# A change to a kernel

A Trainium2 kernel in raw Bass. Each change is traced through the code before it is run; then its result is given, and at the end why.

## The inputs

From the reference program:

~~~python
D_MODEL = 1024
BATCH = 1
SEQ = 512
DEPTH = 2
N_A_LAYERS = DEPTH // 2
N_B_LAYERS = DEPTH - N_A_LAYERS
HEAD_DIM = 64
RWKV_HEADS = D_MODEL // HEAD_DIM
D_DECAY_LORA = max(32, int(round(1.8 * D_MODEL ** 0.5 / 32)) * 32)
D_AAA_LORA = max(32, int(round(1.8 * D_MODEL ** 0.5 / 32)) * 32)
D_MV_LORA = max(32, int(round(1.3 * D_MODEL ** 0.5 / 32)) * 32)
D_GATE_LORA = max(32, int(round(0.6 * D_MODEL ** 0.8 / 32)) * 32)
GN_EPS = 64e-5
N_Q_HEADS = D_MODEL // HEAD_DIM
N_KV_HEADS = 2
GROUP = N_Q_HEADS // N_KV_HEADS
WINDOW = 128
BLOCK = WINDOW
FFN_DIM = 4 * D_MODEL
RMS_EPS = 1e-6
DEPTH_2 = 1
CTX_LEN = 256
GRID_W = 64
RET_W = D_MODEL // 2
RET_HEADS = 4
RET_HEAD_DIM = RET_W // RET_HEADS
FOURIER_W = D_MODEL - RET_W
FOURIER_GROUPS = 4
FOURIER_GROUP_DIM = FOURIER_W // FOURIER_GROUPS
MIX_W = RET_W + FOURIER_W
IN_W = 4 * RET_W + FOURIER_W
D_FF = ((8 * D_MODEL // 3 + 127) // 128) * 128
CONV_WIDTH = 3
CHUNK = 128
ROPE_BASE = 10000.0
NORM_EPS = 1e-6
def setup_inputs(seed=0):
    out = dict(first_inputs(seed))
    for name, value in second_inputs(seed + 1).items():
        if name != "x":
            out[name + "_2"] = value
    return out
def setup_inputs(seed=0):
    import zlib
    import numpy as np
    out = dict(_drawn_inputs(seed))
    spreads = {}
    factors = {'a_w1': 8.0,
     'a_w2': 8.0,
     'a_gn_g': 5.183,
     'a_gn_b': 4.317,
     'kv_norm': 8.0,
     'k_gain': 8.0,
     'b_q_gain': 8.0,
     'b_sinks': 96.64,
     'b_ada_2': 2.683,
     'g_mix_pre_2': 2.745,
     'g_mix_post_2': 17.422,
     'g_ffn_pre_2': 3.058,
     'g_ffn_post_2': 17.031,
     'conv_b_2': 25.625}
    for name, (base, spread) in spreads.items():
        noise = np.random.default_rng([zlib.crc32(name.encode()), seed]).standard_normal(out[name].shape)
        drawn = base * np.exp(spread * noise) if base else spread * noise
        out[name] = __import__('jax').numpy.asarray(drawn.astype(out[name].dtype))
    for name, factor in factors.items():
        out[name] = (out[name] * factor).astype(out[name].dtype)
    return out
~~~

## The kernel

This version passes the check below. Parts that the changes do not touch are left out, as marked.

~~~python
import math
from contextlib import ExitStack, contextmanager
import numpy as np
import concourse.bass as bass
from concourse import mybir
F32 = mybir.dt.float32
F32R = mybir.dt.float32r
ALU = mybir.AluOpType
ACT = mybir.ActivationFunctionType
AX = mybir.AxisListType
P = 128
C = 1024
CB = C // P
T = 512
TB = T // P
HEADS = 16
HD = 64
# ... lines 18 to 20 left out
CTX = 256
# ... lines 22 to 28 left out
HC = 64
NCH = T // HC
COLS = {}
def _columns():
    at = 0
    for name, n in (
        ("ln_mix0", 8), ("ln_mix1", 8), ("ln_mlp0", 8), ("ln_mlp1", 8), ("mu", 48), ("a0", 8),
# ... lines 36 to 42 stand in the diff
    return at
N_COLS = _columns()
# ... lines 45 to 47 left out
def constants():
# ... lines 49 to 64 left out
    for cb in range(CB):
        sel[i, cb, 2 * cb + i // 64] = 1.0
    selt = np.zeros((P, CB * P), np.float32)
    selt[:HEADS] = sel.transpose(2, 1, 0).reshape(HEADS, CB * P)
    seg, col = np.arange(2 * (HC + 1))[None, :] // (HC + 1), np.arange(2 * (HC + 1))[None, :] % (HC + 1)
    tri = (t // HC == seg) * ((t % HC < col) * 1.0 - (t % HC < HC // 2))
# ... lines 71 to 77 stand in the diff
    pos = np.arange(T, dtype=np.float64)
    n_freq = P // 4
    freqs = 10000.0 ** (-np.arange(n_freq, dtype=np.float32) / n_freq)
# ... lines 81 to 98 left out
        self.sem, self.name, self.book, self.n = sem, name, book, 0
        self.first, self.marks = 0, None
    def step(self, *marks):
        self.n += 1
        for m in marks:
            self.book[self.name, m] = self.n
            if self.marks is not None:
                self.marks.append(m)
        return 1
    def at(self, what, loop=None, ago=0):
        v = what if isinstance(what, int) else self.book[self.name, what] if "built" in self.book else self.book.get((self.name, what), 1)
        if loop is None:
            return v
        per = self.book.get((self.name, "per turn", loop.name), 1)
        return loop.i * per + (v - ago * per if (self.name, what) in self.book or isinstance(what, int) else 1)
    def begin(self):
        self.first, self.marks = self.n, []
# ... lines 116 to 128 left out
def program(nc, t, out, book):
    ctx = ExitStack()
    with ctx:
        KB = 1024
        base = 16640
        def at(name, kb, shape, dt=F32):
            return nc.alloc_sbuf_tensor_at(name, [P] + list(shape), dt, offset=base + int(kb * KB))
        slab = ctx.enter_context(nc.sbuf_tensor("slab", [P, (229368 - base) // 4 - 8], F32))
        vec = at("vec", 0, [N_COLS])
        sqs = at("sqs", 2, [N_SQ * P])
        sel = at("sel", 10, [CB, HEADS])
# ... lines 140 to 145 stand in the diff
        wlo = [at(f"wlo{s}", 48 + 4 * s, [1024], F32R) for s in range(SLOTS)]
        A0 = 64
        def sq(name):
            return sqs[:, SQ_AT[name] * P:(SQ_AT[name] + 1) * P]
        def col(name, j=0):
            return vec[:, COLS[name] + j:COLS[name] + j + 1]
        PB = [ctx.enter_context(nc.psum_tensor(f"bank{i}", [P, 512], F32)) for i in range(8)]
        def sem(name):
            return ctx.enter_context(nc.semaphore(name))
        STEP = {}
# ... lines 156 to 166 left out
        def turns(eng, owner, name, n, units):
            mine = [s for s in STEP.values() if s.owner == owner]
            for s in mine:
                s.begin()
            with eng.Fori(0, n) as i:
                yield Loop(name, i, units)
            for s in mine:
                s.end(name, n, units)
        w_raw = [sem(f"w_raw{s}") for s in range(SLOTS)]
        w_hi, w_lo = sem("w_hi"), sem("w_lo")
        phase = sem("phase")
        in_c, in_k, in_v, in_tri = sem("in_c"), sem("in_k"), sem("in_v"), sem("in_tri")
        in_ctx, rc_out, rc_in = sem("in_ctx"), sem("rc_out"), sem("rc_in")
# ... lines 180 to 183 left out
        def phase_done(who):
            phases[who] += 1
            return 4 * phases[who]
        def turn(v, loop):
            return v if loop is None else loop.i * loop.units + v
        lin, x_sum = STEP["pe_lin"], STEP["dve_mlp"]
        def used(u, loop):
            if loop is not None and u < loop.first:
                return lin.at(("used", u + loop.units), loop, ago=1)
            return lin.at(("used", u), loop)
# ... lines 194 to 198 left out
        def x_done(stage, m):
            key = ("x", stage, m)
            return x_sum.at(("last", key) if ("dve_mlp", ("last", key)) in book else key)
        kdup, in_a, in_t = sem("kdup"), sem("in_a"), sem("in_t")
        in_mod = [sem(f"in_mod{i}") for i in range(4)]
        UR, UWO, UM0 = 0, 24, 32
        UKV = UM0 + 64
        UQ = UKV + 4
        UBO = UQ + 8
        UM1 = UBO + 8
        UCTX = UM1 + 64
        UIN = UCTX + 8
# ... lines 211 to 258 left out
        inh, inl = lambda8("inh", 64, F32R), lambda8("inl", 80, F32R)
        TG = [at(f"TG{p}", 96 + 2 * p, [T]) for p in range(2)]
        TV = [at(f"TV{p}", 100 + 2 * p, [T]) for p in range(2)]
        G2, X = lambda8("G2", 160), lambda8("X", 176)
        hidh, hidl = lambda8("hidh", 96, F32R), lambda8("hidl", 112, F32R)
# ... lines 264 to 271 left out
        QF = lambda8("QF", 144)
        BAND = at("BAND", 160, [3, 2 * P])
        S1 = [at(f"S1_{i}", 128 + 2 * i, [T]) for i in range(3)]
# ... lines 275 to 284 left out
        CX = at("CX", 144, [CB, CTX])
        chh, chl = at("chh", 128, [CB, CTX], F32R), at("chl", 136, [CB, CTX], F32R)
        RC = at("RC", 152, [CTX])
        CT = [at(f"CT{i}", 153 + i, [CTX]) for i in range(2)]
# ... lines 289 to 313 left out
        CWT = [at(f"CWT{i}", 200 + 0.125 * i, [4, 2, 2]) for i in range(2)]
# ... lines 315 to 366 left out
        rsp = nc.dram_tensor("rc_spill", (P, CTX), F32).ap()
# ... lines 368 to 372 left out
        def _(sp):
# ... lines 374 to 418 left out
                    sp.wait_ge(dmo.sem, dmo.at(("sum", tag, k - 4), lp))
# ... lines 420 to 422 left out
                    sp.wait_ge(dmo.sem, turn_before(dmo, lambda g: ("sum", g, k + 4), tag, lp))
                sp.dma_start(ADW[k % 4][:], t["w_ada_2"][k * P:(k + 1) * P, bass.ds(n * AC, AC)]).then_inc(in_mod[k % 4], 16)
            def load_turn(layer, u0, tag, n, lp):
                for j in range(8):
                    load(u0 + j, t["mlp_w1"][layer, j * P:(j + 1) * P, bass.ds(n * 1024, 1024)], loop=lp)
                    if layer == 1 and j >= 2:
                        load_modulation(j - 2, tag, n, lp)
                for j in range(8):
# ... lines 431 to 443 stand in the diff
                     dst=lambda r: r[:, 0:512].rearrange("p (a n) -> p a n", a=2))
            sp.dma_start(CPOS[:], t["k_cpos"]).then_inc(in_a, 16)
            sp.dma_start(BAND[:], t["k_band"]).then_inc(in_c, 16)
            for j in range(8):
                load(UQ + j, rows(t["b_wq"], j))
# ... lines 449 to 458 stand in the diff
                load(UIN + j, rows(t["w_in_2"], j))
            sp.wait_ge(lin.sem, lin.at(("used", UCTX + 7)))
            for dst, name in ((COS[:], "k_cos"), (SIN[:], "k_sin"), (RAMP[:], "k_ramp"), (AFT[:], "k_after"), (BEF[:], "k_before"),
# ... lines 462 to 465 left out
            for j in range(4):
                load(UIN + 16 + j, t["w_in_2"][2 * j * P:(2 * j + 2) * P, 2048:2560].rearrange("(a p) n -> p a n", p=P),
                     dst=lambda r: r[:].rearrange("p (a n) -> p a n", a=2))
# ... lines 469 to 484 left out
        def _(act):
# ... lines 486 to 497 left out
                        act.wait_ge(pn.sem, pn.at(("sum", name, kb - 2)))
                    act.activation(SQT[kb % 2][:, :n], xb(kb), ACT.Square).then_inc(an.sem, an.step(("sq", name, kb)))
                act.wait_ge(pn.sem, pn.at(("sum", name, CB - 1)))
                act.activation(RS[:, :n], PB[0][:, :n], ACT.Sqrt, scale=1.0 / C, bias=small[:, 0:1]).then_inc(an.sem, an.step(("root", name)))
            act.wait_ge(STEP["dve_norm"].sem, STEP["dve_norm"].at("eps"))
# ... lines 503 to 508 left out
                    act.wait_ge(STEP["dve_norm"].sem, STEP["dve_norm"].at(("h", kb)))
                else:
                    act.wait_ge(pl.sem, pl.at(("used", n - CB)))
# ... lines 512 to 522 left out
                    act.wait_ge(dm.sem, dm.at(("lo", v - NR)))
# ... lines 524 to 528 left out
                act.activation(xmh[v % NR][:], XM[v % NR][:], ACT.Copy).then_inc(am.sem, am.step(("hi", v)))
# ... lines 530 to 561 left out
                    act.wait_ge(lin.sem, lin.at(("bank", v // 8, m)))
                    act.activation((K_, R, V)[p][:, 4 * half + m, :], PB[m][:], ACT.Copy).then_inc(aprep.sem, aprep.step(("taken", v // 8, m)))
            def squares(cb):
                act.wait_ge(aprep.sem, aprep.at(("taken", cb // 4, cb % 4)))
# ... lines 566 to 640 left out
            act.activation(KNI[0:HEADS, :], PB[4][0:HEADS, :], ACT.Sqrt, scale=1.0 / HD, bias=small[0:HEADS, 1:2]).then_inc(ag.sem, ag.step("root"))
            for cb in range(CB):
                act.wait_ge(STEP["pool_gn"].sem, STEP["pool_gn"].at(("o", cb)))
                act.activation(inh[:, cb, :], TV[cb % 2][:], ACT.Copy).then_inc(ag.sem, ag.step(("hi", cb)))
            act.drain().then_inc(phase, 1)
            act.wait_ge(phase, phase_done("act"))
            amlp, akv, aat = STEP["act_mlp"], STEP["act_kv"], STEP["act_att"]
            dmlp = STEP["dve_mlp"]
            def split_run(u0, n, loop=None):
                for u in range(u0, u0 + n):
                    split_hi(u + 3, loop)
            def gained_hi(name, dst, gain, kb):
                act.activation(dst[:, kb, :], X[:, kb, :], ACT.Copy, scale=col(gain, kb)).then_inc(an.sem, an.step(("hi", name, kb)))
            def square_of(name, kb, block_):
                if kb >= 4:
                    act.wait_ge(pn.sem, pn.at(("sum", name, kb - 4)))
                act.activation(SQ4[kb % 4][:], block_, ACT.Square).then_inc(an.sem, an.step(("sq", name, kb)))
            def root_of(name, bank):
                act.wait_ge(pn.sem, pn.at(("sum", name, CB - 1)))
# ... lines 660 to 694 stand in the diff
            for kb in range(3):
                gained_hi("q", hidh, "ln_mix1", kb)
            split_run(UKV + 1, 3)
# ... lines 698 to 721 left out
            pa, da = STEP["pe_att"], STEP["dve_att"]
            NT = 32
            for i in range(NT + 5):
                if i < NT:
                    act.wait_ge(da.sem, da.at(("nm", i)))
                    st = small[:, 2 + 16 * (i % 4):]
# ... lines 728 to 734 stand in the diff
                    act.wait_ge(pa.sem, pa.at(("tr", k)))
# ... lines 736 to 738 left out
                if i >= 4 and (i - 4) % 2 == 1 and i - 4 < NT:
                    k = i - 4
                    pr_ = k // 2
                    cb, nn = divmod(pr_, 2)
# ... lines 743 to 747 left out
            dad, drt, dff = (STEP["dve_" + n] for n in ("ada", "ret", "ffn"))
# ... lines 749 to 752 left out
            act.activation(LT[1][:, 0:8], LT[1][:, 0:8], ACT.Exp, scale=-1.0).then_inc(aad.sem, aad.step("eabs"))
            split_run(UBO, 8)
# ... lines 755 to 765 stand in the diff
                        ready(kb)
                    if kb >= 2:
                        act.wait_ge(pn.sem, pn.at(("sum", name, kb - 2)))
# ... lines 769 to 776 stand in the diff
                if kb == 3:
                    split_run(UCTX, 1)
            split_run(UCTX + 1, 3)
# ... lines 780 to 789 left out
                act.wait_ge(lin.sem, lin.at(("bank", "ctx", 2 * tb + 1)))
# ... lines 791 to 793 left out
                act.activation(VC[tb][:], PB[2 * tb + 1][:], ACT.Copy).then_inc(art.sem, art.step(("kv", tb)))
# ... lines 795 to 802 left out
                act.wait_ge(lin.sem, lin.at(("bank", "g", m)))
# ... lines 804 to 816 left out
                act.activation(inh[:, 4 + g, :], PB[2 + g % 2][:], ACT.Copy).then_inc(af.sem, af.step(("hi", g)))
# ... lines 818 to 833 left out
                    act.wait_ge(prt.sem, prt.at(("sum", h - 1)))
                act.activation(TQ[0][:], PB[4 + h % 2][:], ACT.Square).then_inc(art.sem, art.step(("sq", h)))
                if h >= 2:
                    act.wait_ge(drt.sem, drt.at(("lo", h - 2)))
                act.activation(RET[h % 2][:], PB[4 + h % 2][:], ACT.Copy).then_inc(art.sem, art.step(("o", h)))
                act.wait_ge(prt.sem, prt.at(("sum", h)))
                if h >= 1:
                    act.wait_ge(drt.sem, drt.at(("n", h - 1)))
                act.activation(RR[:], PB[6][:], ACT.Sqrt, scale=1.0 / P, bias=small[:, 0:1]).then_inc(art.sem, art.step(("root", h)))
                act.wait_ge(drt.sem, drt.at(("ret", h)))
                act.activation(inh[:, h, :], RET[h % 2][:], ACT.Copy).then_inc(art.sem, art.step(("hi", h)))
# ... lines 845 to 862 left out
                        act.wait_ge(lin.sem, lin.at(("bank", name, q, 2 * j + hf), loop))
# ... lines 864 to 877 left out
        def _(dve):
# ... lines 879 to 884 left out
                dve.wait_ge(an.sem, an.at(("root", name)))
# ... lines 886 to 921 left out
                dve.tensor_tensor(xml[v % NR][:], XM[v % NR][:], xmh[v % NR][:].bitcast(F32), ALU.subtract).then_inc(dm.sem, dm.step(("lo", v)))
# ... lines 923 to 932 left out
                dve.wait_ge(aprep.sem, aprep.at(("taken", cb // 4, cb % 4)))
# ... lines 934 to 954 left out
                dve.wait_ge(aprep.sem, aprep.at(("taken", 2 + cb // 4, cb % 4)))
# ... lines 956 to 1051 left out
            dve.wait_ge(ag.sem, ag.at("root"))
# ... lines 1053 to 1055 left out
                dve.wait_ge(ag.sem, ag.at(("hi", cb)))
                dve.tensor_tensor(inl[:, cb, :], TV[cb % 2][:], inh[:, cb, :].bitcast(F32), ALU.subtract).then_inc(dg.sem, dg.step(("lo", cb)))
# ... lines 1058 to 1061 left out
                    dve.wait_ge(dg.sem, dg.at(("lo", cb - 2)))
# ... lines 1063 to 1073 left out
            dve.drain().then_inc(phase, 1)
            dve.wait_ge(phase, phase_done("dve"))
# ... lines 1076 to 1094 stand in the diff
                    nm = name + tag
                    def hidden_lo(m):
                        dve.wait_ge(amlp.sem, amlp.at(("hh", nm, m), lp))
                        dve.wait_ge(STEP["pool_mlp"].sem, STEP["pool_mlp"].at(("hs", nm, m), lp))
                        dve.tensor_tensor(hidl[:, m, :], HS[m % 4][:], hidh[:, m, :].bitcast(F32), ALU.subtract).then_inc(dmlp.sem, dmlp.step(("hl", nm, m)))
                    def modulation_sum(k):
                        past = {"a": 0, "b": 32, "c": 96}[tag] + 16 * (k // 4 + 1)
                        dve.wait_ge(in_mod[k % 4], past if lp is None else lp.i * 32 + past)
                        for v in range(2):
                            w, c_, acc = ADW[k % 4][:, 0:AX_ if v else AC], LT[0][:, 8 * v + k:8 * v + k + 1], ADS[v][:]
                            if k == 0:
                                dve.tensor_scalar(acc, w, c_, None, ALU.mult).then_inc(dmo.sem, dmo.step(("sum", tag, v, k), ("sum", tag, k)))
                            else:
# ... lines 1108 to 1114 stand in the diff
                        dve.wait_ge(lin.sem, lin.at(("bank", nm + "up", m), lp))
                        if m >= 4:
                            dve.wait_ge(amlp.sem, amlp.at(("hh", nm, m - 4), lp))
                            dve.wait_ge(STEP["pool_mlp"].sem, STEP["pool_mlp"].at(("hs", nm, m - 4), lp))
                        dve.scalar_tensor_tensor(HR[m % 4][:], PB[m][:], 0.0, RS[:], ALU.max, ALU.mult).then_inc(dmlp.sem, dmlp.step(("r", nm, m)))
                        if layer == 1 and m == 3:
                            dve.wait_ge(pad.sem, pad.at(("columns", tag), lp))
                            cols = PB[0][:, 0:24].rearrange("p (a b) -> p a b", b=2)
                            to = lambda n, at0: slice(at0 + n * {"a": 0, "c": 3}[tag], at0 + n * {"a": 0, "c": 3}[tag] + n) if lp is None else bass.ds(lp.i * n + n + at0, n)
                            dve.tensor_copy(adac[:, to(4, 0), :], cols[:, 0:4, :]).then_inc(dmo.sem, dmo.step())
                            dve.tensor_copy(adac[:, to(8, 16), 0:1], cols[:, 4:12, 0:1]).then_inc(dmo.sem, dmo.step(("columns", tag)))
                        if m >= 2:
# ... lines 1127 to 1149 stand in the diff
            split_run(UKV + 1, 3)
            dve.wait_ge(dn.sem, k)
            dve.wait_ge(lin.sem, lin.at(("bank", "kv", 0)))
            dve.tensor_tensor(KF[:], PB[1][:], RS[:], ALU.mult).then_inc(dk.sem, dk.step("kf"))
            dve.wait_ge(lin.sem, lin.at(("bank", "kv", 1)))
# ... lines 1155 to 1162 left out
            for m in range(CB):
                dve.wait_ge(lin.sem, lin.at(("bank", "q", m)))
# ... lines 1165 to 1173 stand in the diff
            pa = STEP["pe_att"]
            NT = 32
            for i in range(NT + 5):
                if i < NT:
                    h, nn = 2 * (i // 4) + i % 2, (i // 2) % 2
                    st = small[:, 2 + 16 * (i % 4):]
# ... lines 1180 to 1196 stand in the diff
                    dve.wait_ge(aat.sem, aat.at(("exp", k)))
                    dve.tensor_tensor(st[:, 6:8], st[:, 2:4], st[:, 4:6], ALU.add).then_inc(da.sem, da.step())
# ... lines 1199 to 1203 left out
                    for b in range(2):
                        pb = S1[k % 3][:, b * 256:(b + 1) * 256]
# ... lines 1206 to 1249 left out
            for tb in range(2):
                for d in range(2):
# ... lines 1252 to 1258 stand in the diff
                dve.tensor_tensor(adac[:, 0:16, :], adac[:, 0:16, :], b_ada[:, 0:16].unsqueeze(2).to_broadcast([P, 16, 2]), ALU.add).then_inc(dmo.sem, dmo.step())
                dve.tensor_tensor(adac[:, 16:48, 0], adac[:, 16:48, 0], b_ada[:, 16:48], ALU.add).then_inc(dmo.sem, dmo.step("mod"))
# ... lines 1261 to 1272 left out
                dve.wait_ge(dmlp.sem, dmlp.at(("hl", "mlp1c", CB - 1)))
# ... lines 1274 to 1278 left out
                    dve.wait_ge(aad.sem, aad.at(("hi", name, kb)))
                    dve.scalar_tensor_tensor(dst_l[:, kb, :n], tmp[kb % 2][:, :n], shift(kb), dst_h[:, kb, :n].bitcast(F32), ALU.add, ALU.subtract).then_inc(dad.sem, dad.step(("lo", name, kb)))
                for kb in range(CB):
                    if kb >= 2:
                        dve.wait_ge(dad.sem, dad.at(("lo", name, kb - 2)))
# ... lines 1284 to 1298 left out
                dve.wait_ge(lin.sem, lin.at(("bank", "qk", m)))
# ... lines 1300 to 1414 left out
            dve.wait_ge(fill, 48)
            add_normed(FO, GFP, X2, dff, "out")
# ... lines 1417 to 1424 stand in the diff
            def total(name, bank):
                pe.wait_ge(STEP["act_norm"].sem, STEP["act_norm"].at(("part", name)))
                pe.matmul(bank[:], sq("ones"), PART[name][:], start=True, stop=True).then_inc(pn.sem, pn.step(("total", name)))
# ... lines 1428 to 1662 left out
            for cb in range(CB):
                if cb >= 2:
                    pe.wait_ge(STEP["dve_gn"].sem, STEP["dve_gn"].at(("t2", cb - 2)))
                pe.matmul(PB[5 + cb % 2][:], selt[0:HEADS, chunk(cb)], KNI[0:HEADS, :], start=True, stop=True).then_inc(pg.sem, pg.step(("bc1", cb)))
                pe.matmul(PB[cb % 2][:], selt[:, chunk(cb)], RKS[:], start=True, stop=True).then_inc(pg.sem, pg.step(("bc2", cb)))
# ... lines 1668 to 1674 stand in the diff
                    if k == 0 and m == 0 and zero is not None:
                        pe.wait_ge(zero[0].sem, zero[0].at(zero[1], loop))
                    product(PB[m][:], u0 + k, chunk(m), mh[:, k, :], ml[:, k, :], k == 0, k == CB - 1).then_inc(
                        lin.sem, lin.step(("bank", stage, m), ("used", u0 + k)))
                for k in range(CB):
                    if ready is not None:
# ... lines 1681 to 1695 stand in the diff
            dmo = STEP["dve_mod"]
            def mlp(layer, u0, name, prev):
                def rooted():
                    pe.wait_ge(STEP["act_norm"].sem, STEP["act_norm"].at(("root", name)))
                def work(tag, u, lp):
# ... lines 1701 to 1707 stand in the diff
                    if layer == 1:
                        pe.wait_ge(dmlp.sem, dmlp.at(("r", nm, 0), lp))
                        pe.wait_ge(dmo.sem, dmo.at(("sum", tag, CB - 1), lp))
                        for b in range(AC // P):
                            for v in range(2 if b < AX_ // P else 1):
                                mm = pe.matmul(PB[0][:, 2 * b + v:2 * b + v + 1], ADS[v][:, chunk(b)], sq("ones")[:, 0:1], start=True, stop=True)
                        mm.then_inc(pad.sem, pad.step(("columns", tag)))
                        wide(u + 8, hidh, hidl, nm, lp, ready=(dmlp, ("hl", nm)), free=evicted, zero=(dmo, ("columns", tag)))
# ... lines 1716 to 1726 stand in the diff
            pe.wait_ge(phase, phase_done("pe"))
            pkv, dk = STEP["pe_kv"], STEP["dve_kv"]
            for j in range(4):
                pe.wait_ge(w_lo, UKV + j + 1)
# ... lines 1731 to 1743 stand in the diff
                pe.wait_ge(dk.sem, dk.at("vf"))
# ... lines 1745 to 1747 left out
            def key_value_taken():
# ... lines 1749 to 1755 stand in the diff
            pe.wait_ge(dk.sem, dk.at("qni"))
# ... lines 1757 to 1763 left out
            pa, aat, da = STEP["pe_att"], STEP["act_att"], STEP["dve_att"]
            NT = 32
            for i in range(NT + 3):
                if i < NT:
                    cb, nn, par = i // 4, (i // 2) % 2, i % 2
# ... lines 1769 to 1807 left out
            for k in range(CB):
                pe.wait_ge(dad.sem, dad.at(("lo", "ctx", k)))
                pe.wait_ge(w_lo, UCTX + k + 1)
                for tb in range(2):
                    for hf in range(2):
                        if k == 0:
# ... lines 1814 to 1822 stand in the diff
                for tb in range(2):
                    pe.wait_ge(art.sem, art.at(("kv", tb)))
# ... lines 1825 to 1829 left out
            def states_taken():
# ... lines 1831 to 1837 stand in the diff
                    if k == 0:
                        pe.wait_ge(drt.sem, drt.at(("qk", tb)))
# ... lines 1840 to 1934 left out
        def _(pool):
# ... lines 1936 to 1968 left out
            def mlp(layer, name):
                def work(tag, lp):
                    nm = name + tag
                    for m in range(CB):
                        pool.wait_ge(STEP["dve_mlp"].sem, STEP["dve_mlp"].at(("r", nm, m), lp))
                        if m >= 4:
# ... lines 1975 to 1984 stand in the diff
            for j in range(2):
                for par in range(2):
                    pool.memset(KD[j][par][:], 0.0).then_inc(STEP["pool_mlp"].sem, STEP["pool_mlp"].step("kd"))
            pool.drain().then_inc(phase, 1)
            pool.wait_ge(phase, phase_done("pool"))
# ... lines 1990 to 1997 left out
def layout(x, a):
# ... lines 1999 to 2005 left out
    parts = {
# ... lines 2007 to 2010 left out
        "sinks": down(a["b_sinks"][0]), "c": blocks(a["c_2"][0]), "c_ctx": blocks(a["c_ctx_2"]), "b_ada": blocks(a["b_ada_2"][0]),
        "g_mix_pre": blocks(a["g_mix_pre_2"][0]), "g_mix_post": blocks(a["g_mix_post_2"][0]), "g_ffn_pre": blocks(a["g_ffn_pre_2"][0]),
# ... lines 2013 to 2020 stand in the diff
        arr[n] = f(a[n])[0]
    lora = np.zeros((4, P, C), np.float32)
# ... lines 2023 to 2051 left out
~~~

## The check

Each version is built for the chip and then run in the instruction-level simulator with its race detector on. The run must end, and the outputs must be finite and agree with the reference within bounds. A version can fail by a data race, a semaphore race, a deadlock, NaN or inf, wrong values, a read of memory that it has not written, or a refusal by the build. The simulator fills memory that was never written with NaN and refuses most reads of bytes that still belong to an earlier tile.

## Change 1, to the kernel above

~~~diff
--- before.py
+++ after.py
@@ -36,7 +36,7 @@
         ("k_k", 8), ("k_a", 8), ("r_k", 8), ("gn_g", 8), ("gn_b", 8), ("kv_norm", 8), ("k_gain", 1),
         ("q_gain", 1), ("sinks", 16), ("c", 8), ("c_ctx", 8), ("b_ada", 48), ("g_mix_pre", 8),
         ("g_mix_post", 8), ("g_ffn_pre", 8), ("g_ffn_post", 8), ("decay", 8), ("conv_w", 132),
-        ("conv_b", 44),
+        ("conv_b", 44), ("rise", 8),
     ):
         COLS[name] = at
         at += n
@@ -71,7 +71,7 @@
     d = t + P - np.arange(2 * P)[None, :]
     band = np.where((d >= 0) & (d < P), d, 1e32)
     first = np.where(np.arange(2 * P)[None, :] < P, 1e32, band)
-    band = np.stack([first, band, band], 1)
+    band = -np.stack([first, band, band], 1)
     e = np.arange(896)[None, :] - 384 - i[:, None]
     after = np.maximum(e, 0).astype(np.float32)
     before = np.maximum(-e, 0).astype(np.float32)
@@ -140,6 +140,7 @@
         selt = at("selt", 10.5, [CB * P])
         adac = at("adac", 14.5, [48, 2])
         small = at("small", 14.875, [96])
+        QG, SINKM = small[:, 67:75], small[:, 75:91]
         SLOTS = 4
         raw = [at(f"raw{s}", 16 + 4 * s, [1024]) for s in range(SLOTS)]
         whi = [at(f"whi{s}", 32 + 4 * s, [1024], F32R) for s in range(SLOTS)]
@@ -431,13 +432,17 @@
                     if layer == 1 and j < 2:
                         load_modulation(6 + j, tag, n, lp)
                     load(u0 + 8 + j, t["mlp_w2"][layer, bass.ds(n * 1024 + j * P, P), :], loop=lp)
+                    if layer == 1 and tag == "c" and j == 2:
+                        sp.wait_ge(dmo.sem, dmo.at(("sum", "c", CB - 1)))
+                        sp.wait_ge(rc_out, 16)
+                        sp.dma_start(RC[:], rsp).then_inc(rc_in, 16)
+                        sp.dma_start(CX[:], t["ctx"]).then_inc(in_ctx, 16)
             def load_mlp(layer, u0, name):
                 load_turn(layer, u0, "a", 0, None)
-                with turns(sp, "sp", name, 3 - layer, 16) as lp:
+                with turns(sp, "sp", name, 2, 16) as lp:
                     lp.first = u0 + 16
                     load_turn(layer, u0 + 16, "b", lp.i + 1, lp)
-                if layer == 1:
-                    load_turn(layer, u0 + 48, "c", 3, None)
+                load_turn(layer, u0 + 48, "c", 3, None)
             load_mlp(0, UM0, "mlp0")
             for j in range(4):
                 load(UKV + j, t["w_kv"][2 * j * P:(2 * j + 2) * P, :].rearrange("(a p) n -> p a n", p=P),
@@ -449,10 +454,6 @@
             for j in range(8):
                 load(UBO + j, rows(t["b_wo"], j))
             load_mlp(1, UM1, "mlp1")
-            sp.wait_ge(dmo.sem, dmo.at(("sum", "c", CB - 1)))
-            sp.wait_ge(rc_out, 16)
-            sp.dma_start(RC[:], rsp).then_inc(rc_in, 16)
-            sp.dma_start(CX[:], t["ctx"]).then_inc(in_ctx, 16)
             for j in range(8):
                 load(UCTX + j, rows(t["w_in_2"], j, 512))
             for j in range(6):
@@ -660,35 +661,42 @@
                 act.activation(PART[name][:], bank[:], ACT.Copy).then_inc(an.sem, an.step(("part", name)))
                 act.wait_ge(pn.sem, pn.at(("total", name)))
                 act.activation(RS[:], bank[:], ACT.Sqrt, scale=1.0 / (32 * C), bias=small[:, 0:1]).then_inc(an.sem, an.step(("root", name)))
-            def x_stats(name, prev, dst, gain, last_unit, root=True):
-                for kb in range(CB):
+            def x_stats(name, prev, dst, gain, last_unit, order):
+                for what, kb in order:
                     act.wait_ge(x_sum.sem, x_done(prev, kb))
-                    square_of(name, kb, X[:, kb, :])
-                    if kb == CB - 1:
-                        act.wait_ge(lin.sem, used(last_unit, None))
-                    gained_hi(name, dst, gain, kb)
-                if root:
-                    root_of(name, PB[0])
+                    if what == "square":
+                        square_of(name, kb, X[:, kb, :])
+                    else:
+                        if kb == CB - 1:
+                            act.wait_ge(lin.sem, used(last_unit, None))
+                        gained_hi(name, dst, gain, kb)
+            first_half = [(what, kb) for kb in range(4) for what in ("hi", "square")]
+            inputs_first = first_half + [("hi", kb) for kb in range(4, CB)] + [("square", kb) for kb in range(4, CB)]
+            squares_first = first_half + [("hi", 4), ("hi", 5)] + [("square", kb) for kb in range(4, CB)] + [("hi", 6), ("hi", 7)]
             def mlp(layer, u0, name, prev, last_unit):
-                x_stats(name, prev, inh, f"ln_mlp{layer}", last_unit)
+                x_stats(name, prev, inh, f"ln_mlp{layer}", last_unit, inputs_first)
+                split_run(u0, 1)
+                root_of(name, PB[0])
                 def work(tag, u, lp):
                     nm = name + tag
-                    split_run(u, 8, lp)
+                    split_run(*((u + 1, 7) if tag == "a" else (u, 8)), lp)
                     for m in range(CB):
                         act.wait_ge(dmlp.sem, dmlp.at(("r", nm, m), lp))
                         act.activation(hidh[:, m, :], HR[m % 4][:], ACT.Square).then_inc(amlp.sem, amlp.step(("hh", nm, m)))
-                    split_run(u + 8, 8, lp)
+                    split_run(u + 8, 3, lp)
+                    if layer == 1 and tag == "c":
+                        modulated_hi("ctx", chh, CT, lambda kb: adac[:, kb, 1:2], CTX)
+                    split_run(u + 11, 5, lp)
                 work("a", u0, None)
-                with turns(act, "act", name, 3 - layer, 16) as lp:
+                with turns(act, "act", name, 2, 16) as lp:
                     lp.first = u0 + 16
                     work("b", u0 + 16, lp)
-                if layer == 1:
-                    work("c", u0 + 48, None)
+                work("c", u0 + 48, None)
             split_run(UWO, 8)
             mlp(0, UM0, "mlp0", "wo", UWO + 7)
             act.drain().then_inc(phase, 1)
             act.wait_ge(phase, phase_done("act"))
-            x_stats("kv", "mlp0b", inh, "kv_norm", UM0 + 63, root=False)
+            x_stats("kv", "mlp0c", inh, "kv_norm", UM0 + 63, squares_first)
             dk = STEP["dve_kv"]
             split_run(UKV, 1)
             root_of("kv", PB[0])
@@ -728,7 +736,7 @@
                     h = 2 * (i // 4) + i % 2
                     for b in range(2):
                         pb = S1[i % 3][:, b * 256:(b + 1) * 256]
-                        act.activation(pb, pb, ACT.Exp, bias=st[:, b:b + 1], accum_out=st[:, 2 + b:3 + b]).then_inc(aat.sem, aat.step())
+                        act.activation(pb, pb, ACT.Exp, scale=-1.0, bias=st[:, b:b + 1], accum_out=st[:, 2 + b:3 + b]).then_inc(aat.sem, aat.step())
                     act.activation(st[:, 4:6], st[:, 0:2], ACT.Exp, bias=col("sinks", h)).then_inc(aat.sem, aat.step(("exp", i)))
                 if 2 <= i < NT + 2:
                     k = i - 2
@@ -755,11 +763,11 @@
             act.wait_ge(dmo.sem, dmo.at("cpos"))
             wc = WC[:].rearrange("p a b c -> p (a b c)")
             act.activation(wc, wc, ACT.Exp).then_inc(aad.sem, aad.step("wc"))
-            mlp(1, UM1, "mlp1", "bo", UBO + 7)
             def modulated_hi(name, dst, tmp, shift, n=T, only=range(CB)):
                 for kb in only:
                     act.wait_ge(dad.sem, dad.at(("t", name, kb)))
                     act.activation(dst[:, kb, :n], tmp[kb % 2][:, :n], ACT.Identity, bias=shift(kb)).then_inc(aad.sem, aad.step(("hi", name, kb)))
+            mlp(1, UM1, "mlp1", "bo", UBO + 7)
             def stats_of(name, block_, ready=None, n=T):
                 for kb in range(CB):
                     if ready is not None:
@@ -769,8 +777,6 @@
                     act.activation(SQT[kb % 2][:, :n], block_(kb), ACT.Square).then_inc(an.sem, an.step(("sq", name, kb)))
                 act.wait_ge(pn.sem, pn.at(("sum", name, CB - 1)))
                 act.activation(RS[:, :n], PB[0][:, :n], ACT.Sqrt, scale=1.0 / C, bias=small[:, 0:1]).then_inc(an.sem, an.step(("root", name)))
-            act.wait_ge(dmlp.sem, dmlp.at(("hl", "mlp1c", CB - 1)))
-            modulated_hi("ctx", chh, CT, lambda kb: adac[:, kb, 1:2], CTX)
             for kb in range(CB):
                 act.wait_ge(x_sum.sem, x_done("mlp1c", kb))
                 square_of("lat", kb, X[:, kb, :])
@@ -1076,19 +1082,25 @@
             dmlp, dk, da = STEP["dve_mlp"], STEP["dve_kv"], STEP["dve_att"]
             amlp, akv, aat, pkv = STEP["act_mlp"], STEP["act_kv"], STEP["act_att"], STEP["pe_kv"]
             dve.memset(small[:, 66:67], 64 * RMS_EPS).then_inc(dn.sem, dn.step("eps64"))
+            dve.tensor_scalar(QG, vec[:, COLS["rise"]:COLS["rise"] + CB], col("q_gain"), None, ALU.mult).then_inc(dn.sem, dn.step())
+            dve.tensor_scalar(SINKM, vec[:, COLS["sinks"]:COLS["sinks"] + HEADS], -1.0, None, ALU.mult).then_inc(dn.sem, dn.step("heads"))
             def split_run(u0, n, loop=None):
                 for u in range(u0, u0 + n):
                     split_lo(u + 3, loop)
-            def add_x(stage, loop=None):
+            def add_x(stage, loop=None, follow=None):
                 for m in range(CB):
                     dve.wait_ge(lin.sem, lin.at(("bank", stage, m), loop))
                     dve.tensor_tensor(X[:, m, :], X[:, m, :], PB[m][:], ALU.add).then_inc(dmlp.sem, dmlp.step(("x", stage, m)))
+                    if follow is not None and m in (2, 5):
+                        name, dst_h, dst_l, gain = follow
+                        gained_lo(name, dst_h, dst_l, gain, (m // 3,))
             def gained_lo(name, dst_h, dst_l, gain, only=range(CB)):
                 for kb in only:
                     dve.wait_ge(an.sem, an.at(("hi", name, kb)))
                     dve.scalar_tensor_tensor(dst_l[:, kb, :], X[:, kb, :], col(gain, kb), dst_h[:, kb, :].bitcast(F32), ALU.mult, ALU.subtract).then_inc(dn.sem, dn.step(("lo", name, kb)))
-            def mlp(layer, u0, name, at_end=None):
-                gained_lo(name, inh, inl, f"ln_mlp{layer}")
+            def mlp(layer, u0, name, at_end=None, follow=None):
+                gained_lo(name, inh, inl, f"ln_mlp{layer}", range(2, CB))
+                split_run(u0, 1)
                 k = rstd(name)
                 dve.wait_ge(dn.sem, k)
                 def work(tag, u, lp):
@@ -1108,7 +1120,8 @@
                                 dve.wait_ge(dmo.sem, dmo.at(("sum", tag, v, k - 1), lp))
                                 dve.scalar_tensor_tensor(acc, w, c_, acc, ALU.mult, ALU.add).then_inc(dmo.sem, dmo.step(("sum", tag, v, k), ("sum", tag, k)))
                     for k in range(CB):
-                        split_run(u + k, 1, lp)
+                        if tag != "a" or k > 0:
+                            split_run(u + k, 1, lp)
                         if layer == 1:
                             modulation_sum(k)
                     for m in range(CB):
@@ -1127,23 +1140,23 @@
                             hidden_lo(m - 2)
                     hidden_lo(6)
                     hidden_lo(7)
-                    split_run(u + 8, 8, lp)
-                    if tag == "c":
+                    split_run(u + 8, 3, lp)
+                    if tag == "c" and at_end is not None:
                         at_end()
-                    add_x(nm, lp)
+                    split_run(u + 11, 5, lp)
+                    add_x(nm, lp, follow if tag == "c" else None)
                 work("a", u0, None)
-                with turns(dve, "dve", name, 3 - layer, 16) as lp:
+                with turns(dve, "dve", name, 2, 16) as lp:
                     lp.first = u0 + 16
                     work("b", u0 + 16, lp)
-                if layer == 1:
-                    work("c", u0 + 48, None)
+                work("c", u0 + 48, None)
             split_run(UWO, 8)
-            add_x("wo")
-            mlp(0, UM0, "mlp0")
+            add_x("wo", follow=("mlp0", inh, inl, "ln_mlp0"))
+            mlp(0, UM0, "mlp0", follow=("kv", inh, inl, "kv_norm"))
             dve.drain().then_inc(phase, 1)
             dve.wait_ge(phase, phase_done("dve"))
             dve.memset(QNI[:], 0.0).then_inc(dk.sem, dk.step("qnz"))
-            gained_lo("kv", inh, inl, "kv_norm")
+            gained_lo("kv", inh, inl, "kv_norm", range(2, CB))
             split_run(UKV, 1)
             k = rstd("kv")
             gained_lo("q", hidh, hidl, "ln_mix1", range(3))
@@ -1165,9 +1178,10 @@
                 dve.tensor_tensor(QF[:, m, :], PB[m][:], RS[:], ALU.mult).then_inc(dk.sem, dk.step(("q", m)))
             dve.wait_ge(akv.sem, akv.at("qroot"))
             dve.reciprocal(QNI[0:HEADS, :], QNI[0:HEADS, :]).then_inc(dk.sem, dk.step("qni"))
+            dve.wait_ge(dn.sem, dn.at("heads"))
             for cb in range(CB):
                 dve.wait_ge(pkv.sem, pkv.at(("qbc", cb)))
-                dve.scalar_tensor_tensor(QF[:, cb, :], QF[:, cb, :], col("q_gain"), PB[1 + cb % 2][:], ALU.mult, ALU.mult).then_inc(dk.sem, dk.step(("qn", cb)))
+                dve.scalar_tensor_tensor(QF[:, cb, :], QF[:, cb, :], QG[:, cb:cb + 1], PB[1 + cb % 2][:], ALU.mult, ALU.mult).then_inc(dk.sem, dk.step(("qn", cb)))
             dve.wait_ge(in_c, 16 * 10)
             dve.drain().then_inc(phase, 1)
             dve.wait_ge(phase, phase_done("dve"))
@@ -1180,17 +1194,13 @@
                     dve.wait_ge(pa.sem, pa.at(("s", i)))
                     if i >= 3:
                         dve.wait_ge(pa.sem, pa.at(("tr", i - 3)))
-                    dve.scalar_tensor_tensor(S1[i % 3][:].rearrange("p (a b) -> p a b", a=2), BAND[:, nn:nn + 2, :],
-                                                        -(2.0 ** (-8.0 * (h + 1) / HEADS)),
-                                                        PB[i % 4][:].rearrange("p (a b) -> p a b", a=2), ALU.mult, ALU.add).then_inc(da.sem, da.step(("taken", i)))
-                    k = da.n
-                    dve.wait_ge(da.sem, k)
                     if i >= 4:
                         dve.wait_ge(da.sem, da.at(("den", i - 4)))
-                    dve.tensor_reduce(st[:, 8:10], S1[i % 3][:].rearrange("p (a b) -> p a b", a=2), AX.X, ALU.max).then_inc(da.sem, da.step())
-                    k = da.n
-                    dve.wait_ge(da.sem, k)
-                    dve.tensor_scalar(st[:, 0:2], st[:, 8:10], col("sinks", h), -1.0, ALU.max, ALU.mult).then_inc(da.sem, da.step(("nm", i)))
+                    for b in range(2):
+                        half = slice(b * 256, (b + 1) * 256)
+                        dve.tensor_tensor_reduce(S1[i % 3][:, half], PB[i % 4][:, half], BAND[:, nn + b, :], -(2.0 ** (-8.0 * (h + 1) / HEADS)),
+                                                 SINKM[:, h:h + 1], ALU.add, ALU.min, st[:, b:b + 1]).then_inc(
+                            da.sem, da.step(*([("taken", i), ("nm", i)] if b else [])))
                 if 1 <= i <= NT:
                     k = i - 1
                     st = small[:, 2 + 16 * (k % 4):]
@@ -1252,7 +1262,7 @@
                     dve.tensor_scalar(WC[:, tb, d, :], LG[:, 4 * d:4 * d + 4], CPOS[:, 2 * tb + d:2 * tb + d + 1], None, ALU.mult).then_inc(dmo.sem, dmo.step("cpos"))
                     dve.wait_ge(dmo.sem, dmo.n)
             split_run(UBO, 8)
-            add_x("bo")
+            add_x("bo", follow=("mlp1", inh, inl, "ln_mlp1"))
             def modulations():
                 b_ada = vec[:, COLS["b_ada"]:COLS["b_ada"] + 48]
                 dve.wait_ge(dmo.sem, dmo.at(("columns", "c")))
@@ -1417,8 +1427,8 @@
         @block.tensor
         def _(pe):
             pn, pl = STEP["pe_norm"], STEP["pe_lora"]
-            def sums4(name, bank):
-                for kb in range(CB):
+            def sums4(name, bank, kbs):
+                for kb in kbs:
                     g = kb % 4
                     pe.wait_ge(STEP["act_norm"].sem, STEP["act_norm"].at(("sq", name, kb)))
                     pe.matmul(bank[32 * g:32 * g + 32, :], sq("ones")[:, 0:32], SQ4[g][:], start=kb < 4, stop=kb >= 4).then_inc(pn.sem, pn.step(("sum", name, kb)))
@@ -1668,7 +1678,8 @@
             pe.drain().then_inc(phase, 1)
             pe.wait_ge(phase, phase_done("pe"))
             dmlp = STEP["dve_mlp"]
-            def wide(u0, mh, ml, stage, loop=None, ready=None, free=None, zero=None, late=(), after=None, late_after=None):
+            def wide(u0, mh, ml, stage, loop=None, ready=None, free=None, zero=None, late=(), after=None):
+                banks = [m for m in late if isinstance(m, int)]
                 def block_(k, m):
                     if k == 0 and free is not None:
                         pe.wait_ge(free[0].sem, free[1](m))
@@ -1681,15 +1692,17 @@
                         pe.wait_ge(ready[0].sem, ready[0].at((*ready[1], k), loop))
                     pe.wait_ge(w_lo, turn(u0 + k + 1, loop))
                     for m in (*range(1, CB), 0) if k == 0 and zero is not None else range(CB):
-                        if not (k < 3 and m in late):
+                        if not (k < 3 and m in banks):
                             block_(k, m)
-                    if after is not None and k in after:
-                        after[k]()
-                    if k == 2 and late:
-                        late_after()
+                        if after is not None and (k, m) in after:
+                            after[k, m]()
+                    if k == 2:
                         for m in late:
-                            for k2 in range(3):
-                                block_(k2, m)
+                            if isinstance(m, int):
+                                for k2 in range(3):
+                                    block_(k2, m)
+                            else:
+                                m()
             pad, prt, pf = (STEP["pe_" + n] for n in ("ada", "ret", "four"))
             aad, art, af = (STEP["act_" + n] for n in ("ada", "ret", "four"))
             dad, drt, df, dff = (STEP["dve_" + n] for n in ("ada", "ret", "four", "ffn"))
@@ -1701,7 +1714,8 @@
                     nm = name + tag
                     if tag == "a":
                         wide(u, inh, inl, nm + "up", lp, ready=(STEP["dve_norm"], ("lo", name)), free=(x_sum, lambda m: x_done(prev, m)),
-                             late=(0,), after={0: lambda: sums4(name, PB[0]), 1: lambda: total(name, PB[0])}, late_after=rooted)
+                             late=(rooted, 0), after={(0, 7): lambda: sums4(name, PB[0], range(4)), (1, 7): lambda: sums4(name, PB[0], range(4, CB)),
+                                                      (2, 4): lambda: total(name, PB[0])})
                     else:
                         wide(u, inh, inl, nm + "up", lp, free=(x_sum, lambda m: turn_before(x_sum, lambda g: ("x", name + g, m), tag, lp)))
                     evicted = (dmlp, lambda m: dmlp.at(("r", nm, m), lp))
@@ -1716,11 +1730,10 @@
                     else:
                         wide(u + 8, hidh, hidl, nm, lp, ready=(dmlp, ("hl", nm)), free=evicted)
                 work("a", u0, None)
-                with turns(pe, "pe", name, 3 - layer, 16) as lp:
+                with turns(pe, "pe", name, 2, 16) as lp:
                     lp.first = u0 + 16
                     work("b", u0 + 16, lp)
-                if layer == 1:
-                    work("c", u0 + 48, None)
+                work("c", u0 + 48, None)
             wide(UWO, inh, inl, "wo")
             mlp(0, UM0, "mlp0", "wo")
             pe.drain().then_inc(phase, 1)
@@ -1731,13 +1744,13 @@
                 for a in range(2):
                     kb = 2 * j + a
                     pe.wait_ge(STEP["dve_norm"].sem, STEP["dve_norm"].at(("lo", "kv", kb)))
+                    if kb == 7:
+                        total("kv", PB[0])
                     for m in range(2):
                         product(PB[1 + m][:], UKV + j, slice(a * 256 + m * P, a * 256 + (m + 1) * P), inh[:, kb, :], inl[:, kb, :], kb == 0, kb == 7).then_inc(
                             lin.sem, lin.step(("bank", "kv", m), ("used", UKV + j)))
-                if j == 1:
-                    sums4("kv", PB[0])
-                if j == 2:
-                    total("kv", PB[0])
+                if j in (1, 2):
+                    sums4("kv", PB[0], range(4 * j - 4, 4 * j))
             def key_value():
                 pe.wait_ge(STEP["act_kv"].sem, STEP["act_kv"].at("ksq"))
                 pe.matmul(PB[3][:], sq("blk64"), HS[2][:], start=True, stop=True).then_inc(pkv.sem, pkv.step("kmean"))
@@ -1749,7 +1762,7 @@
                 pe.wait_ge(STEP["act_kv"].sem, STEP["act_kv"].at("kroot"))
                 pe.wait_ge(STEP["act_kv"].sem, STEP["act_kv"].at("vk"))
             pe.wait_ge(STEP["act_norm"].sem, STEP["act_norm"].at(("root", "kv")))
-            wide(UQ, hidh, hidl, "q", ready=(STEP["dve_norm"], ("lo", "q")), late=(1, 2, 3, 4), after={1: key_value}, late_after=key_value_taken)
+            wide(UQ, hidh, hidl, "q", ready=(STEP["dve_norm"], ("lo", "q")), late=(key_value_taken, 1, 2, 3, 4), after={(1, 7): key_value})
             for cb in range(CB):
                 pe.wait_ge(STEP["act_kv"].sem, STEP["act_kv"].at(("qsq", cb)))
                 pe.matmul(PB[0][0:HEADS, :], sel[:, cb, :], SQT[cb % 2][:], start=cb == 0, stop=cb == CB - 1).then_inc(pkv.sem, pkv.step(("qsum", cb)))
@@ -1814,9 +1827,10 @@
                             pe.wait_ge(x_sum.sem, x_done("mlp1c", 2 * tb + hf))
                         token_product(PB[2 * tb + hf][:], UCTX + k, slice(512 * hf, 512 * hf + 512), chh[:, k, chunk(tb)], chl[:, k, chunk(tb)], k == 0, k == CB - 1).then_inc(
                             lin.sem, lin.step(("bank", "ctx", 2 * tb + hf), ("used", UCTX + k)))
-                if k == 2:
+                if k == 1:
                     pe.wait_ge(x_sum.sem, x_done("mlp1c", 4))
-                    sums4("lat", PB[4])
+                if k in (1, 2):
+                    sums4("lat", PB[4], range(4 * k - 4, 4 * k))
                 if k == 3:
                     total("lat", PB[4])
             def states():
@@ -1831,7 +1845,7 @@
                 for d in range(2):
                     pe.wait_ge(art.sem, art.at(("state", d)))
             pe.wait_ge(STEP["act_norm"].sem, STEP["act_norm"].at(("root", "lat")))
-            wide(UIN, inh, inl, "qk", ready=(dad, ("lo", "lat")), free=(x_sum, lambda m: x_done("mlp1c", m)), late=(0, 1, 2, 3), after={1: states}, late_after=states_taken)
+            wide(UIN, inh, inl, "qk", ready=(dad, ("lo", "lat")), free=(x_sum, lambda m: x_done("mlp1c", m)), late=(states, 2, 3, states_taken, 0, 1))
             for k in range(CB):
                 pe.wait_ge(w_lo, UIN + 8 + k + 1)
                 for tb in range(TB):
@@ -1975,10 +1989,9 @@
                             pool.wait_ge(STEP["dve_mlp"].sem, STEP["dve_mlp"].at(("hl", nm, m - 4), lp))
                         pool.tensor_tensor(HS[m % 4][:], HR[m % 4][:], HR[m % 4][:], ALU.mult).then_inc(STEP["pool_mlp"].sem, STEP["pool_mlp"].step(("hs", nm, m)))
                 work("a", None)
-                with turns(pool, "pool", name, 3 - layer, 16) as lp:
+                with turns(pool, "pool", name, 2, 16) as lp:
                     work("b", lp)
-                if layer == 1:
-                    work("c", None)
+                work("c", None)
             mlp(0, "mlp0")
             pool.drain().then_inc(phase, 1)
             pool.wait_ge(phase, phase_done("pool"))
@@ -2013,8 +2026,9 @@
         "g_ffn_post": blocks(a["g_ffn_post_2"][0]),
         "decay": np.concatenate([down(a["ret_decay_fwd_2"][0]), down(a["ret_decay_bwd_2"][0])], 1),
         "conv_w": blocks(a["conv_w_2"][0]), "conv_b": blocks(a["conv_b_2"][0]),
+        "rise": 2.0 ** (8.0 * (2 * np.arange(CB)[None, :] + np.arange(P)[:, None] // HD + 1) / HEADS),
     }
-    arr["vec"] = np.ascontiguousarray(np.concatenate([parts[n] for n in COLS], 1))
+    arr["vec"] = np.ascontiguousarray(np.concatenate([f(parts[n]).astype(np.float32) for n in COLS], 1))
     assert arr["vec"].shape == (P, N_COLS)
     arr["a_w_rkv"] = f(a["a_w_rkv"])[0]
     for n in ("a_wo", "b_wq", "b_wo", "a_w1", "a_w2", "a_a1", "a_a2", "a_g1", "a_g2", "w_ada_2", "w_in_2", "w_out_2", "w_up_2", "w_down_2"):
~~~

### Trace

1. Hunks in order.
- `COLS` gains `rise` (8 columns). `band` is negated. `QG`, `SINKM` become views of `small` columns 67:75 and 75:91.
- SP: the `RC`/`CX` loads move into turn "c" of layer 1 at j == 2. Both layers now run "a", two loop turns of "b", then "c".
- Act: `x_stats` takes an order. One split run is hoisted before `root_of`. `modulated_hi("ctx")` moves into work "c". Exp gets scale=-1.0.
- DVE: `QG`/`SINKM` are computed. `add_x` takes `follow`, which calls `gained_lo` for kb 0 and 1 after m 2 and 5. `at_end` moves earlier. Three score instructions become two `tensor_tensor_reduce`.
- PE: `sums4` takes a range, and `wide` takes callables in `late` and (k, m) keys in `after`. The kv, lat and qk placements change.
- Pool: the same a/b/c turns. Host layout: `rise` is added and `vec` is cast.

2. Does `vec` still fit below `sqs` at 2 KB? The printed widths sum to 88 through `a0`, 136 through `kv_norm`, 154 through `sinks`, 218 through `b_ada`, 250 through `g_ffn_post`, 258 with `decay`, 390 with `conv_w`, 434 with `conv_b`, and 442 with `rise`. That is 1768 bytes, under 2048. `small` has 96 columns; `st` for i%4 = 3 starts at column 50 and its used columns stay below 66, and column 66 holds eps. Columns 67 to 90 are free in the printed lines; uses in left-out lines cannot be seen.

3. Is the attention algebra intact? `rise` is 2^(8(h+1)/16) with h = 2*cb + p//64, which is 1/slope. The `QF` block cb with partition half par matches h = 2*(i//4) + i%2. PB is then s/slope, and adding -d and multiplying by -slope gives -(s - slope*d). Min with -sink gives minus the maximum, and Exp with scale -1 and that bias gives exp(s - slope*d - max). Masked entries become about +1e32*slope, whose Exp is 0. The numbers agree.

4. Are the new score instructions ordered? They read one PSUM and one SBUF tensor, within the limit of one PSUM tensor input that the Trainium skill's PSUM page gives. `S1[i % 3]` keeps the wait on ("tr", i-3), and `st` keeps ("den", i-4). The marks `taken` and `nm` sit on b = 1, and the count includes the b = 0 increment too. `SINKM` and `QG` are covered by `dve.wait_ge(dn.sem, dn.at("heads"))`. Whether the builder takes a [P,1] operand as the reduce's initial value is not shown.

5. Does SP lock up at j == 2 of "c"? It waits on ("sum", "c", 7). DVE reaches that sum after `split_run(u + 7, 1)`, which splits unit u+10. The load of u+10, `load(u0 + 8 + j, ...)` with j = 2, is issued just before the wait. The modulation loads 6 and 7 were issued at j = 0 and 1. No cycle here.

6. Does the moved ctx work lock up? Act and DVE both stop after splitting up to u+13. Splitting u+13 can need u+9 to be consumed, and PE consumes it after ("hl", 1), which is already issued. Act waits on ("t", "ctx", kb), and DVE in `at_end` waits on ("hi", "ctx", kb), alternating with two `CT` buffers. The removed act wait on ("hl", "mlp1c", 7) still stands on DVE as `dve.wait_ge(dmlp.sem, dmlp.at(("hl", "mlp1c", CB - 1)))`, ahead of the t values. The exact addresses of `HR`, `HS`, `ADW` and `ADS` are left out.

7. Does `follow` work for "wo"? DVE in `add_x("wo")` at m = 2 waits on ("hi", "mlp0", 0). Act, after `split_run(UWO, 8)`, enters `mlp(0, ...)`, waits for x 0 and issues hi 0. No barrier lies between. Writing `inl[:, 0]` is safe, because bank 2 finishing at k = 7 implies every k = 0 product is done. The same reading holds for "bo" on the printed act lines.

8. Does `follow` work for "kv"? The DVE call is `mlp(0, UM0, "mlp0", follow=("kv", inh, inl, "kv_norm"))`. In work "c", `add_x(nm, lp, follow if tag == "c" else None)` runs m = 0, 1, 2, then `gained_lo(..., (0,))`, whose first line is `dve.wait_ge(an.sem, an.at(("hi", name, kb)))` with name "kv", kb 0. Only after m = 3..7 and hi 1 does DVE reach `dve.drain().then_inc(phase, 1)`.

9. Who issues ("hi", "kv", 0)? Act, in `x_stats("kv", "mlp0c", ...)`. Its preceding lines, unchanged, are `mlp(0, UM0, "mlp0", "wo", UWO + 7)`, `act.drain().then_inc(phase, 1)`, `act.wait_ge(phase, phase_done("act"))`. `phase_done` returns 4 * phases, and the visible incrementers at this barrier are act, dve, pe and pool, one each. Act therefore passes only after DVE's own increment.

10. Could the counter meet the wait in another way? `step` makes `an` strictly increasing, and the kv hi gets a value above all act norm steps before the barrier, ("root", "mlp0") being the last. No earlier act instruction can raise `an` to it. The phase count stays one short of its multiple of four while DVE holds. PE and Pool reach their drains and also wait.

11. In the old order DVE ran the whole `gained_lo("kv", ...)` after its own phase wait, so this cycle is new: DVE waits for act's hi, act waits for the phase, and the phase waits for DVE.

12. Remaining places, briefly. In the kv block the sums at j = 1, 2 and the total at kb = 7 follow act's order hi 4, hi 5, squares 4 to 7, hi 6, hi 7; square 4 needs only sum 0, issued at j = 1, which needs lo 3. For "mlp0", `sums4` at (0,7) and (1,7) needs squares whose waits are on earlier sums. No second cycle is visible.

13. Weighing: the builder's acceptance of the reduce operand and unseen buffer addresses are only possible troubles. The cycle of steps 8 to 10 is met on every schedule, at the end of the first MLP, well before attention. The forecast is a hang there.

Verdict before the run: it deadlocks (chance of passing: 3 in 100).

### Result

The version deadlocked.

~~~text
DeadlockException: Deadlock detected!
simulate(): machine quiescent with 16 timeline(s) still parked — deadlock:
  The program has branches, so an instruction said to be still to come may never run.
  Core 0: ACT is stuck at I-2644 (EventSemaphore, just before kernel.p
~~~

## Trying a fix

Steps 8 to 10 found this cycle. The cut message agrees: ACT is parked at I-2644, an EventSemaphore, likely its phase wait. Only ("hi", "kv", 0) and ("hi", "kv", 1) must precede ACT's drain; square 4 needs a PE sum issued after the barrier.

~~~diff
--- before.py
+++ after.py
@@ -695,7 +695,8 @@
             split_run(UWO, 8)
             mlp(0, UM0, "mlp0", "wo", UWO + 7)
+            x_stats("kv", "mlp0c", inh, "kv_norm", UM0 + 63, [("hi", 0), ("hi", 1)])
             act.drain().then_inc(phase, 1)
             act.wait_ge(phase, phase_done("act"))
-            x_stats("kv", "mlp0c", inh, "kv_norm", UM0 + 63, squares_first)
+            x_stats("kv", "mlp0c", inh, "kv_norm", UM0 + 63, [("square", 0), ("square", 1)] + squares_first[4:])
             dk = STEP["dve_kv"]
             split_run(UKV, 1)
~~~

ACT now supplies both values that DVE awaits before either engine signals the phase. Each waits for its X block, whose finished bank puts the last reads of `inh` by PE behind it. The squares stay behind the barrier, so the use of `SQ4` is unchanged. Each mark is still issued once. The remaining risk is a later fault, in attention or the moved context work, whose left-out buffer addresses were never exercised. Chance of passing: 77 in 100.

The patched version passed the check.

The run confirms that raising the two marks before ACT's drain clears the deadlock; it was simulated, not run on a chip. The patch cures the fault. It keeps the barrier and all of `follow`, and changes only the order of ACT's list: hi 0 and hi 1 now stand before the drain, so square 0 comes after hi 1, while squares 0 and 1 stay behind the phase wait as in change 1. Dropping `follow` from DVE's `mlp(0, ...)` and widening the kv range would also break the cycle, at that overlap's cost.

## Why change 1 failed

The deciding rule comes from the code: each engine issues its stream in order, and a count of four cannot fill while one of its four contributors waits for a mark that another engine raises only behind that same count. The parent kernel was protected because its kv `gained_lo` ran wholly after DVE's phase wait. The Trainium skill's hang page names unsatisfiable semaphore waits as a cause of hangs, so a chip would hang too (not run).

The trace in hindsight. The forecast was right, and steps 8 to 10 decided it. Step 2's free columns, step 4's reduce operand and step 6's addresses rested on left-out lines or an unshown builder rule. The patched version keeps all those lines, so its pass settles that the check accepts them, and that no cycle remains at the places of steps 5, 6, 7 and 12; it settles nothing about a chip. The trace named no certain second fault.

To carry over. When a wait is moved ahead of a barrier that needs the waiting engine's own increment, check that the instruction which raises its mark does not stand behind that barrier on the other engine.
